# A change to a kernel

A Trainium2 kernel in Tile for eight cores. Each change is traced through the code before it is run; then its result is given, and at the end why.

## The inputs

From the reference program:

~~~python
D_MODEL = 1024
BATCH = 1
SEQ = 4096
DEPTH = 1
HEAD_DIM = 64
MIX_WIDTH = D_MODEL
ATTN_WIDTH = MIX_WIDTH // 2
ATTN_Q_HEADS = ATTN_WIDTH // HEAD_DIM
ATTN_KV_HEADS = 2
KV_WIDTH = ATTN_KV_HEADS * HEAD_DIM
WINDOW = 128
ATTN_BLOCK = 128
RWKV_WIDTH = MIX_WIDTH // 4
RWKV_HEADS = RWKV_WIDTH // HEAD_DIM
DECAY_LORA = 64
ICLR_LORA = 64
RWKV_LN_EPS = 64e-5
GLA_VAL_WIDTH = MIX_WIDTH // 4
GLA_HEADS = 4
GLA_VAL_DIM = GLA_VAL_WIDTH // GLA_HEADS
GLA_KEY_WIDTH = GLA_VAL_WIDTH // 2
GLA_KEY_DIM = GLA_KEY_WIDTH // GLA_HEADS
GLA_GATE_LORA = 16
GLA_GATE_NORMALIZER = 16.0
GLA_CHUNK = 64
IN_SPLITS = (ATTN_WIDTH, KV_WIDTH, KV_WIDTH, ATTN_WIDTH,
             3 * RWKV_WIDTH, RWKV_WIDTH,
             GLA_KEY_WIDTH, GLA_KEY_WIDTH, GLA_VAL_WIDTH, GLA_VAL_WIDTH)
IN_WIDTH = 2 * ATTN_WIDTH + 2 * KV_WIDTH + 4 * RWKV_WIDTH + 2 * GLA_KEY_WIDTH + 2 * GLA_VAL_WIDTH
NORM_EPS = 1e-6
kernel_name = "hybrid_swa_rwkv7_gla_parallel_heads"
~~~

The reference program's inputs, by name, type and shape, before any split over the cores:

~~~text
x: bfloat16 [1, 4096, 1024]
c: bfloat16 [1, 1024]
ada_w: bfloat16 [1, 1024, 3072]
ada_b: bfloat16 [1, 3072]
norm_pre: bfloat16 [1, 1024]
norm_post: bfloat16 [1, 1024]
w_in: bfloat16 [1, 1024, 3072]
w_out: bfloat16 [1, 1024, 1024]
attn_sinks: bfloat16 [1, 8]
rwkv_mu_rkv: bfloat16 [1, 768]
rwkv_mu_w: bfloat16 [1, 1024]
rwkv_mu_a: bfloat16 [1, 1024]
rwkv_w0: bfloat16 [1, 256]
rwkv_w1: bfloat16 [1, 1024, 64]
rwkv_w2: bfloat16 [1, 64, 256]
rwkv_a0: bfloat16 [1, 256]
rwkv_a1: bfloat16 [1, 1024, 64]
rwkv_a2: bfloat16 [1, 64, 256]
rwkv_k_k: bfloat16 [1, 256]
rwkv_k_a: bfloat16 [1, 256]
rwkv_r_k: bfloat16 [1, 4, 64]
rwkv_ln_w: bfloat16 [1, 256]
rwkv_ln_b: bfloat16 [1, 256]
gla_gk1: bfloat16 [1, 1024, 16]
gla_gk2: bfloat16 [1, 16, 128]
gla_gk_b: bfloat16 [1, 128]
gla_norm_w: bfloat16 [1, 64]
~~~

## The kernel

This version passes the check below. Parts that the changes do not touch are left out, as marked.

~~~python
import numpy as np
import ml_dtypes
from concourse import mybir, bass
from concourse.libnrt import (
    PhysicalAddress,
    get_dma_mask_from_physical,
    logical_to_physical_core_id,
)
BF = mybir.dt.bfloat16
F32 = mybir.dt.float32
U16 = mybir.dt.uint16
A = mybir.AluOpType
AF = mybir.ActivationFunctionType
AX = mybir.AxisListType
GROUPS = [list(range(8))]
ALL = ("core_a", "core_b", "hbm")
NP_BF = ml_dtypes.bfloat16
def input_shard_spec():
    return {"ada_w": (None, None, ALL), "ada_b": (None, ALL)}
def _constants():
    t = np.arange(128)
    ident = np.eye(128)
# ... lines 23 to 72 left out
def _per_core():
    tab = np.zeros((8, 128, 12), np.float32)
    for c in range(8):
        tab[c, :, 0] = 1.0 if c > 0 else 0.0
        for j in range(1, 8):
            tab[c, :, j] = 1.0 if j == c else 0.0
    return tab
def kernel(tc, ins, outs, dbg=None):
# ... lines 81 to 92 left out
    V, S, P, PE = nc.vector, nc.scalar, nc.gpsimd, nc.tensor
# ... lines 94 to 98 left out
    ):
        S.preload_act_table_set("natural_log_exp_and_others")
        rot = [0]
        def bank(tag):
            if tag == "pB":
                rot[0] ^= 1
                tag = f"t{rot[0]}"
            return gr.tile([128, 512], F32, name=tag, tag=tag, bufs=2 if tag == "pA" else 1)
        def pair(p):
            if p == 2:
                return bank("t0"), bank("t1")
            if p == 3:
                return bank("pA"), bank("pA")
            return bank(f"w{p}a"), bank(f"w{p}b")
        def after(later, earlier):
            tc.add_manual_dep(later.ins, earlier.ins.name, mybir.DependencyInfo(mybir.DependencyClass.NoSync, mybir.DependencyReason.DATA), reason="table order")
# ... lines 115 to 118 left out
        def sb(shape, dt, name, pool=ap):
            return pool.tile(shape, dt, name=name, tag=share.get(name, name))
# ... lines 121 to 125 left out
        def C(name):
            o, n = offs[name]
            return cst[:, o : o + n]
        arena = sb([128, 29696], BF, "arena", wp)
        W = {}
# ... lines 131 to 134 left out
        def win(k, col, n):
            for (lo, hi), t in W.items():
                if lo <= col and col + n <= hi:
                    return t[:, k, col - lo : col - lo + n]
# ... lines 139 to 141 left out
        TK = w_out_f[:, 0:4096].rearrange("p (a i n) -> p a i n", a=2, i=4)
        X = w_out_f[:, 4096:6144].rearrange("p (a i e n) -> p a i e n", a=2, i=4, e=2)
        GS = arena[:, 24576:28672].rearrange("p (a i n) -> p a i n", a=2, i=4)
# ... lines 145 to 183 left out
        def load_w(lo, hi, eng):
            for (a, b), t in W.items():
                if a <= lo and hi <= b:
                    return eng.dma_start(out=t[:, :, lo - a : hi - a], in_=w_src[:, :, lo:hi])
# ... lines 188 to 193 left out
        Z = sb([128, 2, 8, 4, 64], BF, "Z")
# ... lines 195 to 226 left out
        Q = nc.sync
        gate_dma = Q.dma_start(out=gk1[:], in_=ins["gla_gk1"][0].rearrange("(k p) n -> p k n", p=128))
        tc.add_manual_dep(gate_dma.ins, mine_inst.ins.name, mybir.DependencyInfo(mybir.DependencyClass.Sync, mybir.DependencyReason.DATA), reason="weights behind the broadcast")
        def load(*a_, **k_):
            d = Q.dma_start(*a_, **k_)
            after(d, gate_dma)
# ... lines 233 to 258 left out
        def par(nm, j=0):
            o, n = rb[nm]
            return pvb[:, o + j : o + j + 1]
        def parn(nm):
            o, n = rb[nm]
            return pvb[:, o : o + n]
# ... lines 265 to 325 left out
        def project(col, n=128, rhs_lo=128, rhs_n=512):
            ps = bank("pA")
            for k in range(8):
                PE.matmul(ps[0:n, 0:rhs_n], win(k, col, n), hT[:, k, rhs_lo : rhs_lo + rhs_n], start=k == 0, stop=k == 7)
            return ps
        lastnle = []
        tanhs = []
        def tanh(o, i_, **kw):
            t = S.activation(o, i_, AF.Tanh, **kw)
            for l_ in lastnle:
                after(t, l_)
            tanhs.append(t)
        def shift_mix(j, o):
            col = 1280 + 128 * j
            ps = project(col)
            hp = bank("w1a")
            for k in range(8):
                PE.matmul(hp[:, 0:1], win(k, col, 128), hT[:, k, 127:128], start=k == 0, stop=k == 7)
            t1 = wk.tile([128, 514], BF, name="t1", tag="t1")
            mu = par("rwkv_mu_rkv", j)
            S.activation(t1[:, 2:514], ps[:], AF.Copy, scale=mu)
            S.activation(t1[:, 1:2], hp[:, 0:1], AF.Copy, scale=mu)
            V.scalar_tensor_tensor(o, ps[:], omu[:, j : j + 1], t1[:, 1:513], A.mult, A.add)
            return o
# ... lines 350 to 359 left out
        def key(p):
# ... lines 361 to 363 left out
            sq = wk.tile([128, 512], BF, name="sq", tag="bA", bufs=3)
# ... lines 365 to 367 left out
            ssk = wk.tile([128, 512], F32, name="ssk", tag="fA")
# ... lines 369 to 371 left out
            rn = wk.tile([128, 512], F32, name="rn", tag="fB")
# ... lines 373 to 390 left out
        rr, vv, rt, at, bt, kt, bonus = [], [], [], [], [], [], []
        def project_rv(p):
            rv.append((shift_mix(0 + p, rrk[:, p, :]), shift_mix(4 + p, sb([128, 512], BF, f"vv{p}")[:])))
        rv = []
        lws = []
        for p in range(2):
            ps = bank("pB")
            PE.matmul(ps[:], w2a[:, 0, 128 * p : 128 * p + 128], lmid[:], start=True, stop=True)
            lw = wk.tile([128, 512], F32, name="lw", tag="fA")
# ... lines 400 to 408 left out
        def prepare(p):
            lw = lws[p]
            bcum = wk.tile([128, 512], F32, name="bcum", tag="fB")
# ... lines 412 to 419 left out
            def chunks(ap_):
                return ap_.rearrange("p (c t) -> p c t", t=64)
# ... lines 422 to 429 left out
            am = wk.tile([128, 512], BF, name="am", tag="bB", bufs=3)
# ... lines 431 to 434 left out
            km = wk.tile([128, 512], BF, name="km", tag="bC", bufs=3)
# ... lines 436 to 439 left out
            rkk = wk.tile([128, 512], BF, name="rkk", tag="rkk")
# ... lines 441 to 448 left out
        def add_bonus(p, rkk):
            ps = bank("pA")
            PE.matmul(ps[:], hblk[:, p, :], rkk[:], start=True, stop=True)
            bo = sb([128, 512], BF, f"bonus{p}")
            V.tensor_mul(bo[:], ps[:], vv[p])
            bonus.append(bo)
        QT = sb([128, 2, 8, 64], BF, "QT")
        MT = sb([128, 2, 8, 128], BF, "MT")
        P.memset(MT[:], 0.0)
        Yl = sb([128, 2, 8, 64], BF, "Yl")
        def chunk_phase(p):
# ... lines 460 to 467 left out
            UA = wk.tile([128, 4, 2, 2, 64], BF, name="UA", tag=f"UA{p}", bufs=1)
            Tt = wk.tile([128, 4, 2, 64], BF, name="Tt", tag=f"Tt{p}", bufs=1)
            AkV = wk.tile([128, 4, 2, 64], BF, name="AkV", tag=f"AkV{p}", bufs=1)
            def tview(t):
                return t[:].rearrange("p (i e t) -> p i e t", i=4, e=2)
# ... lines 473 to 520 left out
            for c in range(2):
                qm, dy = (b_[:].rearrange("p (i n) -> p i n", i=4) for b_ in pair(p))
                sl = slice(64 * c, 64 * c + 64)
                for i in range(4):
                    for e in range(2):
                        es = slice(64 * e, 64 * e + 64)
                        W_ = X[sl, p, i, e, 0:64]
# ... lines 528 to 563 left out
        gab = wk.tile([128, 512], F32, name="gab", tag="fA")
# ... lines 565 to 573 left out
        gd = wk.tile([128, 512], F32, name="gd", tag="fB")[:].rearrange("p (i t) -> p i t", t=128)
        V.tensor_tensor(gd, gb4, gb4[:, :, 63:64].to_broadcast([128, 4, 128]), A.subtract)
        V.tensor_scalar(gd, gd, 80.0, -80.0, A.min, A.max)
        gep = wk.tile([128, 512], BF, name="gep", tag="t1")
        gem = wk.tile([128, 512], BF, name="gem", tag="t1")
# ... lines 579 to 598 left out
        def q_proj(g):
            ps = project(128 * g)
            for e in range(2):
                S.activation(q_aug[0:64, 2 * g + e, :], ps[64 * e : 64 * e + 64, :], AF.Copy, scale=0.125)
# ... lines 603 to 648 left out
        def exchange(dst, src):
            with tc.collective(replica_groups=GROUPS, shared_outs=[dst], sems=1) as cc:
                inc = cc.remote_dma_broadcast_einops(dst, src[:], remote_sem=cc.sems[0], repeat="R p f -> S p R f")
                cc.wait_inc(cc.sems[0], inc, acquire=[dst])
# ... lines 653 to 656 left out
        def texp(*a_, **k_):
            t = S.activation(*a_, **k_)
            after(t, table[0])
            exps.append(t)
        def attend(i, g, cur, prv):
            for h4 in range(4):
                lq = q_aug[:, 4 * g + h4, 128 * i : 128 * i + 128]
                hs_ = slice(128 * h4, 128 * h4 + 128)
                PE.matmul(prv[:, hs_], lq, k_aug[:, g, 128 * i : 128 * i + 128], start=True, stop=True)
                PE.matmul(cur[:, hs_], lq, k_aug[:, g, 128 * i + 128 : 128 * i + 256], start=True, stop=True)
            V.copy_predicated(cur[:].rearrange("p (h t) -> p h t", h=4), prevm[:].unsqueeze(1).to_broadcast([128, 4, 128]), prv[:].rearrange("p (h t) -> p h t", h=4))
            nm = wk.tile([128, 4], F32, name="nm", tag="nm", bufs=4)
            V.tensor_reduce(nm[:], cur[:].rearrange("p (h t) -> p h t", h=4), AX.X, A.max)
            skg = sinks[:, 4 * g : 4 * g + 4]
            V.scalar_tensor_tensor(nm[:], nm[:], -1.0, nsinks[:, 4 * g : 4 * g + 4], A.mult, A.min)
            es_ = wk.tile([128, 4], F32, name="es", tag="es", bufs=4)
            V.tensor_tensor(es_[:], skg, nm[:], A.add)
            texp(es_[:], es_[:], AF.Exp)
            rs = wk.tile([128, 4], F32, name="rs", tag="rs", bufs=4)
            Pm = wk.tile([128, 512], BF, name="Pm", tag="bA", bufs=3)[:].rearrange("p (h t) -> p h t", h=4)
            for h4 in range(4):
                hs_ = slice(128 * h4, 128 * h4 + 128)
                texp(Pm[:, h4, :], cur[:, hs_], AF.Exp, bias=nm[:, h4 : h4 + 1], accum_out=rs[:, h4 : h4 + 1])
            def rest():
                V.tensor_tensor(rs[:], rs[:], es_[:], A.add)
                V.reciprocal(rs[:], rs[:])
                dg = wk.tile([128, 512], BF, name="dg", tag="bC", bufs=3)[:].rearrange("p (h t) -> p h t", h=4)
                pt = cur
                for h4 in range(4):
                    hs_ = slice(128 * h4, 128 * h4 + 128)
                    V.tensor_scalar_mul(dg[:, h4, :], C("ident"), rs[:, h4 : h4 + 1])
                    PE.matmul(pt[:, hs_], Pm[:, h4, :], dg[:, h4, :], start=True, stop=True)
                PT = wk.tile([128, 4, 128], BF, name="PT", tag="PT")
                S.copy(PT[:].rearrange("p h t -> p (h t)"), pt[:])
                PTc = wk.tile([128, 512], BF, name="PTc", tag="bB", bufs=3)[:].rearrange("p (h t) -> p h t", h=4)
                V.tensor_tensor(PTc, PT[:], C("causal_t").unsqueeze(1).to_broadcast([128, 4, 128]), A.mult)
                op = cur
                for e in range(2):
                    o = op[64 * e : 64 * e + 64, 0:256]
                    PE.matmul(o, Va[:, i, 64 * g : 64 * g + 64], PT[:, e::2, :], start=True, stop=False)
                    PE.matmul(o, dV[:, i, 64 * g : 64 * g + 64], PTc[:, e::2, :], start=False, stop=True)
                S.copy(att[:, 2 * g : 2 * g + 2, 128 * i : 128 * i + 128], op[:, 0:256].rearrange("p (u t) -> p u t", u=2))
            return rest
        epsr = sb([128, 1], F32, "epsr")
        V.memset(epsr[:], 64e-5)
        epsg = sb([128, 1], F32, "epsg")
        V.memset(epsg[:], 1e-5)
        Hall = arena[:, 27520:28416].rearrange("p (j n) -> p j n", j=7)
        def fold_rwkv():
            ps = bank("t1")
            V.tensor_copy(Hall[:, 0, :].rearrange("p (u n) -> p u n", u=2), xa_r[:, 0, :].rearrange("p (u n) -> p u n", u=2)[:, :, 128:192])
            for j in range(1, 7):
                for p in range(2):
                    o = ps[:, 256 * p + 64 * (j % 4) : 256 * p + 64 * (j % 4) + 64]
                    PE.matmul(o, xa[p][:, j, 0:128], Hall[:, j - 1, 64 * p : 64 * p + 64], start=True, stop=True)
                    V.tensor_tensor(Hall[:, j, 64 * p : 64 * p + 64], o, xa[p][:, j, 128:192], A.add)
            ps = bank("t1")
            for j in range(7):
                PE.matmul(ps[:, 0:128], idt[:, j, :], Hall[:, j, :], start=j == 0, stop=j == 6)
            for e in range(2):
                es = slice(64 * e, 64 * e + 64)
                V.tensor_copy(SinBD[es, :, es], ps[es, 0:128].rearrange("p (u n) -> p u n", u=2))
        def head_norm(m, h, yb, mb):
            yp, mp = bank(yb), bank(mb)
            cols = slice(256 * h, 256 * h + 256)
            for u in range(2):
                o = yp[:, 256 * u : 256 * u + 256]
                if m == 0:
                    PE.matmul(o, SinBD[:, u, :], GT[u][:, cols], start=True, stop=False)
                    PE.matmul(o, C("ident"), Yloc[u][:, cols], start=False, stop=True)
                else:
                    PE.matmul(o, SgBD[:, 128 * u : 128 * u + 128], qg[:, cols], start=True, stop=False)
                    PE.matmul(o, C("ident"), Gloc[:, u, cols], start=False, stop=True)
            yr = wk.tile([128, 1024], BF, name="yr", tag=f"UA{m}", bufs=1)
            ysq, ri = yr[:, 0:512], yr[:, 512:1024]
            S.activation(ysq, yp[:], AF.Square)
            PE.matmul(mp[:], C("mean_blk"), ysq, start=True, stop=True)
            lr = wk.tile([128, 512], F32, name="lr", tag="fB")
            texp(lr[:], mp[:], AF.Ln, bias=epsg[:] if m else epsr[:])
            texp(ri, lr[:], AF.Exp, scale=-0.5)
            if m:
                V.scalar_tensor_tensor(un[:, 2:4, cols], yp[:].rearrange("p (u n) -> p u n", u=2), hln[:, 4:5], ri.rearrange("p (u n) -> p u n", u=2), A.mult, A.mult)
            else:
                for u in range(2):
                    us = slice(256 * u, 256 * u + 256)
                    V.scalar_tensor_tensor(un[:, u, cols], yp[:, us], hln[:, u : u + 1], ri[:, us], A.mult, A.mult)
                    V.scalar_tensor_tensor(un[:, u, cols], un[:, u, cols], hln[:, 2 + u : 3 + u], bonus[u][:, cols], A.add, A.add)
        GT, Yloc = [], []
        for p in range(2):
            gp, yp = pair(2)
            for ch in range(8):
                for e in range(2):
                    es = slice(64 * e, 64 * e + 64)
                    cs = slice(64 * ch, 64 * ch + 64)
                    PE.matmul(gp[es, cs], Pst[es, p, ch, 0:64], QT[es, p, ch, :], start=True, stop=True)
                    PE.matmul(yp[es, cs], Pst[es, p, ch, 64:128], QT[es, p, ch, :], start=True, stop=True)
            g_ = sb([128, 512], BF, f"GT{p}")
            S.copy(g_[:], gp[:])
            y_ = sb([128, 512], BF, f"Yloc{p}")
            V.tensor_tensor(y_[:], yp[:], Yl[:, p, :, :].rearrange("p c t -> p (c t)"), A.add)
            GT.append(g_)
            Yloc.append(y_)
        un = sb([128, 4, 512], BF, "un")
        ps = project(2304)
        gq = sb([128, 512], BF, "gq")
        S.activation(gq[:], ps[:], AF.Copy, scale=float(32.0**-0.5))
        ps_k = project(2432)
        gkt = sb([128, 512], BF, "gkt")
        S.copy(gkt[:], ps_k[:])
        Vg = sb([128, 4, 256], BF, "Vg")
        for i in range(4):
            ps = bank("pA")
            for k in range(8):
                PE.matmul(ps[:, 0:256], hT[:, k, 128 + 128 * i : 256 + 128 * i], win(k, 2560, 256), start=k == 0, stop=k == 7)
            S.copy(Vg[:, i, :], ps[:, 0:256])
        pv00 = attend(0, 0, bank("w0a"), bank("w1b"))
        pv00()
        pv10 = attend(1, 0, bank("w1a"), bank("w1b"))
        pv10()
        pv01 = attend(0, 1, bank("w0b"), bank("w1b"))
        V.tensor_mul(gkt[:], gkt[:], gem[:])
        for h in range(4):
            hs_ = slice(32 * h, 32 * h + 32)
            eng = V if h % 2 == 0 else P
            eng.tensor_mul(Zq[hs_, :, h, :], gq[hs_, :].rearrange("p (i t) -> p i t", t=128), gep[hs_, :].rearrange("p (i t) -> p i t", t=128))
        qg = sb([128, 512], BF, "qg")
        V.tensor_mul(qg[:], gq[:], gef[:])
        ktok = sb([128, 4, 128], BF, "ktok")
        ps_t = bank("pB")
        for i in range(4):
            tok = slice(128 * i, 128 * i + 128)
            PE.matmul(ps_t[:, tok], gkt[:, tok], C("ident"), start=True, stop=True)
        S.copy(ktok[:].rearrange("p i t -> p (i t)"), ps_t[:])
        for i in range(4):
            tok = slice(128 * i, 128 * i + 128)
            ps = bank("pB")
            PE.matmul(ps[:], gkt[:, tok], Zq[:, i, :, :].rearrange("p h t -> p (h t)"), start=True, stop=True)
            graw = wk.tile([128, 512], BF, name="graw", tag=("Tt0", "AkV0", "Tt1", "AkV1")[i], bufs=1)
            S.copy(graw[:], ps[:])
            P.tensor_tensor(Gat[:, i, :].rearrange("p (h t) -> p h t", h=4), graw[:].rearrange("p (h t) -> p h t", h=4), C("causal_t").unsqueeze(1).to_broadcast([128, 4, 128]), A.mult)
        Rst = sb([128, 5, 64], BF, "Rst")
        Rf = sb([128, 64], F32, "Rf")
        for i in range(4):
            ps = bank("pB")
            for h in range(4):
                PE.matmul(ps[32 * h : 32 * h + 32, 0:64], ktok[:, i, 32 * h : 32 * h + 32], Vg[:, i, 64 * h : 64 * h + 64], start=True, stop=True, tile_position=(0, 32 * h))
            nxt = gde[:, i + 1 : i + 2]
            if i == 0:
                V.tensor_scalar_mul(Rf[:], ps[:, 0:64], nxt)
            else:
                V.tensor_tensor(Rf[:], ps[:, 0:64], Rf[:], A.add)
                V.tensor_scalar_mul(Rf[:], Rf[:], nxt)
            V.tensor_copy(Rst[:, i + 1, :], Rf[:])
        V.tensor_copy(xchg_g[:, 0:64], Rf[:])
        V.tensor_copy(xchg_g[:, 64:65], gde[:, 5:6])
        V.memset(xchg_g[:, 65:66], 0.0)
        Gloc = arena[:, 28672:29696].rearrange("p (u n) -> p u n", u=2)
        for u in range(2):
            ps = bank("pB")
            for i in range(4):
                for e in range(2):
                    h = 2 * u + e
                    o = ps[64 * e : 64 * e + 64, 128 * i : 128 * i + 128]
                    PE.matmul(o, Vg[:, i, 64 * h : 64 * h + 64], Gat[:, i, 128 * h : 128 * h + 128], start=True, stop=i == 0)
                    if i > 0:
                        PE.matmul(o, Rst[:, i, :], Zq[:, i, h, :], start=False, stop=True)
            S.copy(Gloc[:, u, :], ps[:])
        pv01()
        exchange(xa_g, xchg_g)
        pv11 = attend(1, 1, bank("w0a"), bank("w1b"))
        nc.sync.dma_start(out=w_out[:], in_=ins["w_out"][0].rearrange("(k p) n -> p k n", p=128))
        xr = Z[:].rearrange("p a c z t -> p (a c z t)").rearrange("p (i d) -> p i d", i=4)
        nc.sync.dma_start(out=xr, in_=x[0, bass.ds(pid * 512, 512), :].rearrange("(i p) d -> p i d", p=128))
        ot = xr
        sga = sb([128, 4, 512], BF, "sga")
        sgr = sb([128, 2, 512], BF, "sgr")
        sgg = sb([128, 2, 512], BF, "sgg")
        ng = [0]
        sgt = sb([128, 2, 512], BF, "sgt")
        def gate(col, dst, u, h):
            ps = bank("pA")
            for v in range(2):
                for k in range(8):
                    PE.matmul(ps[:, 256 * v : 256 * v + 256], win(k, col + 128 * v, 128), hT[:, k, 128 + 256 * h : 384 + 256 * h], start=k == 0, stop=k == 7)
            ng[0] ^= 1
            e_ = arena[:, 25472 + 1024 * ng[0] : 26496 + 1024 * ng[0]].bitcast(F32)
            S.activation(e_, ps[:], AF.Exp, scale=-1.0)
            sg = sgt[:, ng[0], :].rearrange("p (v n) -> p v n", v=2)
            S.activation(e_, e_, AF.Ln, bias=1.0)
            S.activation(sgt[:, ng[0], :], e_, AF.Exp, scale=-1.0)
            o = dst[:, u : u + 2, 256 * h : 256 * h + 256]
            V.tensor_copy(o, ps[:].rearrange("p (v n) -> p v n", v=2))
            V.tensor_tensor(o, o, sg, A.mult)
        Sg = sb([128, 64], F32, "Sg")
        Sga = sb([128, 64], F32, "Sga")
        gDr = sb([128, 8], F32, "gDr")
        def fold_gla():
            gm = arena[:, 6144:7040].bitcast(F32).rearrange("p (n j) -> p n j", j=7)
            gsc = arena[:, 7040:7936].bitcast(F32).rearrange("p (n j) -> p n j", j=7)
            pass
            P.tensor_copy(gDr[:, 0:7], xa_g[:, 0:7, 64])
            P.memset(gDr[:, 0:1], 0.0)
            P.tensor_copy(gm, xa_g[:, 0:7, 0:64].rearrange("p j n -> p n j"))
            gdb = arena[:, 7936:8832].bitcast(F32).rearrange("p (n j) -> p n j", j=7)
            P.tensor_copy(gdb, gDr[:, 0:7].unsqueeze(1).to_broadcast([128, 64, 7]))
            V.tensor_tensor_scan(gsc.rearrange("p n j -> p (n j)"), gdb.rearrange("p n j -> p (n j)"), gm.rearrange("p n j -> p (n j)"), 0.0, A.mult, A.add)
            V.tensor_tensor(gsc, gsc, tab[:, 1:8].unsqueeze(1).to_broadcast([128, 64, 7]), A.mult)
            V.tensor_reduce(Sga[:], gsc, AX.X, A.add)
            for h in range(4):
                hs_ = slice(32 * h, 32 * h + 32)
                P.tensor_copy(SgBD[hs_, 64 * h : 64 * h + 64], Sga[hs_, :])
        pv11()
        def apply_gates(i, eng):
            cols = slice(128 * i, 128 * i + 128)
            for t, dst in ((sga, att[:, :, cols]), (sgr, un[:, 0:2, cols]), (sgg, un[:, 2:4, cols])):
                eng.tensor_mul(dst, dst, t[:, :, cols])
        jk = sb([128, 512], BF, "jk")
        def finish(i, pr, on_act):
            banks = [bank(b_) for b_ in pr]
            tok = slice(128 * i, 128 * i + 128)
            yps = []
            s2 = wk.tile([128, 2], F32, name="s2", tag="s2")
            def proj(hf, ks):
                for k in ks:
                    PE.matmul(banks[hf][:], att[:, k, tok] if k < 4 else un[:, k - 4, tok], w_out[:, k, 512 * hf : 512 * hf + 512], start=k == 0, stop=k == 7)
            if i < 2:
                for ks in (range(4), range(4, 6), range(6, 8)):
                    proj(0, ks)
                    proj(1, ks)
            for hf in range(2):
                ps = banks[hf]
                if i >= 2:
                    proj(hf, range(8))
                S.activation(jk[:], ps[:], AF.Square, accum_out=s2[:, hf : hf + 1])
                o1 = wk.tile([128, 512], BF, name="o1", tag="o1", bufs=2)
                yps.append(o1)
                if on_act:
                    continue
                V.tensor_tensor(o1[:], ps[:], gg_row[:, 512 * hf : 512 * hf + 512], A.mult)
            s1 = wk.tile([128, 1], F32, name="s1", tag="s1")
            V.tensor_tensor(s1[:], s2[:, 0:1], s2[:, 1:2], A.add)
            texp(s1[:], s1[:], AF.Ln, scale=1.0 / 1024, bias=eps6[:])
            texp(s1[:], s1[:], AF.Exp, scale=-0.5)
            for hf in range(2):
                fs = slice(512 * hf, 512 * hf + 512)
                if on_act:
                    S.activation(yps[hf][:], banks[hf][:], AF.Copy, scale=s1[:])
                    V.tensor_mul(yps[hf][:], yps[hf][:], gg_row[:, fs])
                    V.tensor_add(ot[:, i, fs], yps[hf][:], xr[:, i, fs])
                    continue
                V.scalar_tensor_tensor(ot[:, i, fs], yps[hf][:], s1[:], xr[:, i, fs], A.mult, A.add)
        fold_rwkv()
        gate(2048, sgr, 0, 1)
        gate(2048, sgr, 0, 0)
        gate(2816, sgg, 0, 0)
        gate(768, sga, 0, 0)
        fold_gla()
        gate(1024, sga, 2, 0)
        gg = sb([128, 8], F32, "gg")
        V.tensor_mul(gg[:], ada[:, 16:24], parn("norm_post"))
        gg_hi = sb([128, 8], BF, "gg_hi")
        gg_lo = sb([128, 8], BF, "gg_lo")
        V.tensor_copy(gg_hi[:], gg[:])
        V.tensor_sub(gg_lo[:], gg[:], gg_hi[:])
        gg_row = sb([128, 1024], BF, "gg_row")
        for hf in range(2):
            ps = bank("pA")
            for k in range(4):
                kk = 4 * hf + k
                PE.matmul(ps[:, 128 * k : 128 * k + 128], gg_hi[:, kk : kk + 1].to_broadcast([128, 128]), C("ident"), start=True, stop=False)
                PE.matmul(ps[:, 128 * k : 128 * k + 128], gg_lo[:, kk : kk + 1].to_broadcast([128, 128]), C("ident"), start=False, stop=True)
            S.copy(gg_row[:, 512 * hf : 512 * hf + 512], ps[:])
        pv20 = attend(2, 0, bank("w0b"), bank("w1b"))
        pv20()
        gate(2816, sgg, 0, 1)
        gate(768, sga, 0, 1)
        head_norm(0, 0, "t0", "pA")
        gate(1024, sga, 2, 1)
        head_norm(1, 0, "t1", "pA")
        pv21 = attend(2, 1, bank("w1a"), bank("w1b"))
        pv21()
        apply_gates(0, V)
        finish(0, ('w0a', 'w0b'), False)
        head_norm(0, 1, "t0", "pA")
        apply_gates(1, V)
        finish(1, ('w1a', 'w1b'), False)
        pv30 = attend(3, 0, bank("w1a"), bank("w1b"))
        pv30()
        pv31 = attend(3, 1, bank("w1b"), bank("t0"))
        pv31()
        head_norm(1, 1, "t1", "pA")
        apply_gates(2, V)
        finish(2, ('pA', 'pA'), False)
        apply_gates(3, V)
        finish(3, ('w1a', 'w1b'), False)
        tc.no_sync_barrier()
        parts = ((0, 0, 512), (0, 512, 1024), (1, 0, 1024), (2, 0, 1024), (3, 0, 512), (3, 512, 1024))
        recv = [arena[:, 7168 * i : 7168 * i + 7168].rearrange("p (r d) -> p r d", r=7) for i in range(4)]
        out_v = out[0].rearrange("(r i p) d -> i p r d", r=8, p=128)
        with tc.collective(replica_groups=GROUPS, shared_outs=recv, sems=len(parts)) as cc:
            for arm in tc.SwitchCoreId([mybir.EngineType.Pool], n=256):
                r = arm.logical % 8
                base = arm.logical - r
                dst = logical_to_physical_core_id(base, arm.node_id_4)
                to = PhysicalAddress.from_phys(dst)
                def mask(q):
                    return get_dma_mask_from_physical(logical_to_physical_core_id(base + q, arm.node_id_4), dst)
                if r:
                    for q, (i, lo, hi) in enumerate(parts):
                        cc.remote_dma(recv[i][:, r - 1, lo:hi], ot[:, i, lo:hi], remote_sem=cc.sems[q], pid=to.pnc, routing_id=arm.pa.rid, dma_engine_mask=mask(r))
                else:
                    cc.wait_entry_barrier(synchronizes=recv)
                    n = sum(bin(mask(q)).count("1") for q in range(1, 8))
                    for q, (i, lo, hi) in enumerate(parts):
                        cc.wait_inc(cc.sems[q], n, acquire=[recv[i][:, :, lo:hi]])
            for i, lo, hi in parts:
                nc.sync.dma_start(out=out_v[i][:, 0, lo:hi], in_=ot[:, i, lo:hi], cond=(pid == 0), cond_hint=True)
                nc.sync.dma_start(out=out_v[i][:, 1:8, lo:hi], in_=recv[i][:, :, lo:hi], cond=(pid == 0), cond_hint=True)
~~~

## The check

Each version is built for the chip and then run in the instruction-level simulator with its race detector on. The run must end, and the outputs must be finite and agree with the reference within bounds. A version can fail by a data race, a semaphore race, a deadlock, NaN or inf, wrong values, a read of memory that it has not written, or a refusal by the build. The simulator fills memory that was never written with NaN and refuses most reads of bytes that still belong to an earlier tile. Tile gives a tile its slot at its first write; tiles of one tag take their slots in the order in which the code first writes them, while other ready work may be reordered; a deadlock over slots is found when the kernel is built.

## Change 1, to the kernel above

~~~diff
--- before.py
+++ after.py
@@ -865,7 +865,6 @@
             for h in range(4):
                 hs_ = slice(32 * h, 32 * h + 32)
                 P.tensor_copy(SgBD[hs_, 64 * h : 64 * h + 64], Sga[hs_, :])
-        pv11()
         def apply_gates(i, eng):
             cols = slice(128 * i, 128 * i + 128)
             for t, dst in ((sga, att[:, :, cols]), (sgr, un[:, 0:2, cols]), (sgg, un[:, 2:4, cols])):
@@ -905,9 +904,10 @@
                     V.tensor_add(ot[:, i, fs], yps[hf][:], xr[:, i, fs])
                     continue
                 V.scalar_tensor_tensor(ot[:, i, fs], yps[hf][:], s1[:], xr[:, i, fs], A.mult, A.add)
-        fold_rwkv()
+        pv11()
         gate(2048, sgr, 0, 1)
         gate(2048, sgr, 0, 0)
+        fold_rwkv()
         gate(2816, sgg, 0, 0)
         gate(768, sga, 0, 0)
         fold_gla()
@@ -934,7 +934,6 @@
         gate(1024, sga, 2, 1)
         head_norm(1, 0, "t1", "pA")
         pv21 = attend(2, 1, bank("w1a"), bank("w1b"))
-        pv21()
         apply_gates(0, V)
         finish(0, ('w0a', 'w0b'), False)
         head_norm(0, 1, "t0", "pA")
@@ -942,10 +941,11 @@
         finish(1, ('w1a', 'w1b'), False)
         pv30 = attend(3, 0, bank("w1a"), bank("w1b"))
         pv30()
+        pv21()
         pv31 = attend(3, 1, bank("w1b"), bank("t0"))
         pv31()
         head_norm(1, 1, "t1", "pA")
-        apply_gates(2, V)
+        apply_gates(2, P)
         finish(2, ('pA', 'pA'), False)
         apply_gates(3, V)
         finish(3, ('w1a', 'w1b'), False)
~~~

### Trace

1. The diff, hunk by hunk.
 - `pv11()` leaves its place after `fold_gla`'s definition. It touches PSUM tag `w0a` and SBUF tags `bC`, `PT`, `bB`.
 - `pv11()` now stands where `fold_rwkv()` stood, and `fold_rwkv()` (tag `t1`, `Hall`, `SinBD`) follows two `gate` calls (tag `pA`, `sgr`).
 - `pv21()` leaves its place before `apply_gates(0, V)`. It touches the `w1a` tile of `attend(2, 1, ...)`.
 - `pv21()` now stands after `pv30()`.
 - `apply_gates(2, P)` replaces `apply_gates(2, V)`, on `att`, `un`, `sga`, `sgr`, `sgg`.

2. `pv11` first. Its `cur` is `bank("w0a")`, taken before the output-weight load. Which later tile takes `w0a`? Only `finish(0, ('w0a', 'w0b'), False)`. Both the old and the new call of `pv11()` precede it. Between the two call sites only definitions and the allocation of `jk` stand, so the call itself hardly moves. This closes.

3. `fold_rwkv` after two gates. `Hall` is arena columns 27520 to 28416. The gate scratch is `25472 + 1024 * ng[0]`: the first trip has ng=1 and takes 26496 to 27520, the second has ng=0 and takes 25472 to 26496. The upper end 27520 only touches the start of `Hall`. The banks are `pA` against `t1`. `SinBD` is first read after this point in `head_norm(0, 0, "t0", "pA")`, still later than the fold. No stale read arises here.

4. `apply_gates(2, P)` runs `tensor_mul` on `att`, `un` and the gate tiles, all made with `sb(...)` or slices of such tiles in bf16. Of the memories, the Trainium skill's GPSIMD page forbids that engine only PSUM, and no operand is in PSUM. The readers in `finish(2, ...)` get their wait from Tile. The operand move is legal.

5. Now the deferred `pv21`. `pv21 = attend(2, 1, bank("w1a"), bank("w1b"))` binds `cur` to a `w1a` tile; call it A. `bank` gives every tag except `pA` `bufs=1`, so `w1a` has one slot. In `rest`, A is written again by `PE.matmul(pt[:, hs_], ...)` and `PE.matmul(o, ...)`, and last read by `S.copy(att[:, 2 * g ...], op[:, 0:256]...)`. A is therefore released only after `pv21()`'s last copy.

6. The next `w1a` tiles in code order are B, in `finish(1, ('w1a', 'w1b'), False)`, and C, in `pv30 = attend(3, 0, bank("w1a"), bank("w1b"))`. B's first write is `proj(0, range(4))`, which needs the slot of A. C's first write is the score matmul into `cur`, which needs the slot of B. So C waits for B, B waits for A's release, and A waits for `pv21()`.

7. Could `pv21()` simply be scheduled early, since its code order is later but its data are ready? Its inputs `rs`, `es_`, `Pm` and A come from `attend(2, 1)`, so data alone would permit it. Its new tiles decide: `dg` has tag `bC`, `PT` has tag `PT`, `PTc` has tag `bB`. Tiles of one tag are first written in code order. `pv30()` is now called before `pv21()`, so the `dg` of `pv30` is first written before the `dg` of `pv21`, and likewise for `PT`.

8. What does the `dg` of `pv30` need? `V.tensor_scalar_mul(dg[:, h4, :], C("ident"), rs[:, h4 : h4 + 1])` reads `rs`, filled by `texp(Pm[:, h4, :], cur[:, hs_], AF.Exp, ..., accum_out=...)`, which reads C. The ring is: `dg` of `pv21` behind `dg` of `pv30`; that behind the scores in C; C behind B; B behind the release of A; A behind the matmuls of `pv21` that read its own `dg`. Extra buffers in `bC` (three) do not break it, since order of first write, not space, holds it. The unprinted buffer count of `PT` does not matter either.

9. Was the ring there before? `pv21()` came before `finish(1)` and `pv30()`, so A was released before B was written, and its `dg` preceded that of `pv30`. The `w1b` half stays harmless: `prv` of `attend(2, 1)` ends with `copy_predicated` inside `attend`.

10. Weighing: hunks 1, 2 and 5 show no fault on the printed lines. The deferral of `pv21()` past two later owners of the single `w1a` slot, and past `pv30()`, closes a wait cycle on every schedule that keeps tag order. The forecast is a deadlock over slots, found while the kernel is built, before any value is computed.

Verdict before the run: it deadlocks (chance of passing: 3 in 100).

### Result

The version deadlocked.

~~~text
concourse.bass_interp.DeadlockException: Deadlock detected!
Tile w1a_2653 (needed by I-2656, InstMatmult from kernel.py::880) is waiting for a slot of tag 'w1a' (without tag= or offset=, a tile's tag is its name) of pool 'gr' (bufs=1); all of that tag's slots are held by w1a_2577.
Tile w1b_2685 (needed by I-2686, InstMatmult from kernel.py::665) is waiting for a slot of tag 'w1b' (without tag= or offset=, a tile's tag is its name) of pool 'gr' (bufs=1); all of that tag's slots are held by w1b_2654.
If the tiles on a line above must be live at the same time, raise bufs= for their tag or give some of them another tag.
Core 0, ins I-2657, InstMatmult from kernel.py::880 deadlocked waiting for instruction I-2656, InstMatmult from kernel.py::880 to start in instruction I-2657
Core 0, ins I-2658, InstMatmult from kernel.py::880 deadlocked waiting for instruction I-2657, InstMatmult from kernel.py::880 to start in instruction I-2658
Core 0, ins I-2672, InstActivation from kernel.py::889 deadlocked waiting for instruction I-2669, InstMatmult from kernel.py::880 to complete in instruction I-2672
Core 0, ins I-2674, InstTensorTensor from kernel.py::894 deadlocked waiting for instruction I-2672, InstActivation from kernel.py::889 to complete in instruction I-2674
Core 0, ins I-2675, InstActivation from kernel.py::889 deadlocked waiting for instruction I-2672, InstActivatio
~~~

## Trying a fix

Steps 5 to 8 found it. `w1a_2577` is tile A of `attend(2, 1, ...)`; `w1a_2653` is B, for `finish(1, ...)` at line 880. `w1b_2685`, wanted at 665, waits behind `w1b_2654`. `pv21()` must precede `finish(1, ...)`, which still leaves it deferred. The message is cut.

~~~diff
--- before.py
+++ after.py
@@ -939,8 +939,8 @@
         head_norm(0, 1, "t0", "pA")
         apply_gates(1, V)
+        pv21()
         finish(1, ('w1a', 'w1b'), False)
         pv30 = attend(3, 0, bank("w1a"), bank("w1b"))
         pv30()
-        pv21()
         pv31 = attend(3, 1, bank("w1b"), bank("t0"))
         pv31()
~~~

A is now released before `finish(1, ...)` writes its `w1a` tile, and the `dg` and `PT` of `pv21` again precede those of `pv30`, so both parts of the ring open. Between `attend(2, 1, ...)` and the new call, the printed lines take only `w0a`, `w0b`, `t0` and `pA` in PSUM. The moved `fold_rwkv()` and the Pool gating of block 2 stay; a fault there could rest on left-out lines. Chance of passing: 91 in 100.

The patched version passed the check.

The pass confirms that the slot ring is open, and the patch cures the fault; the patched version was not run on a chip. "`pv21()` must precede `finish(1, ...)`" says too much: `finish(1)` writes no tile of `bC`, `PT` or `bB`, so by the code a call before `pv30()` would do. The patch gives up the deferral past `finish(1)` and `pv30()`. The moved `fold_rwkv()` and the Pool gating passed along with it.

## Why change 1 failed

The check's rule on slots decides: tiles of one tag are first written in the order of the code, while other ready work may be reordered. A late call may therefore run early, unless its own new tiles stand behind those of a call that waits for the bank it holds.

Before the change, `pv21()` stood ahead of both `finish(1, ...)` and `pv30()`. Neither the bank nor the order of `dg`, `PT` and `PTc` then made it wait for them.

On a chip. The build stops while the instructions are being ordered, so no program exists and nothing reaches a chip.

The trace in hindsight. The forecast of the trace was right. Steps 7 and 8 decided it: the order of first writes of `dg` closes the ring, and the late release of `w1a` alone would not.

Step 9 is false in "The `w1b` half stays harmless". The `prv` of `attend(2, 1)` is indeed released early, but the message shows a wait for `w1b` too: the ring also runs through the `w1b` tile of `finish(1)`, for which the `prv` of `attend(3, 0)` waits. Step 10 speaks of "hunks 1, 2 and 5" where the diff has four hunks; the last one holds both the new `pv21()` call and `apply_gates(2, P)`.

Step 4 rests partly on a guess, as the declaration of `att` is left out. `apply_gates(2, P)` remains in the patched version, which settles that doubt for this check. The moves of `pv11()` and `fold_rwkv()` remain too, and the printed part of the message names neither.

To carry over. When a deferred call that frees a slot of a full tag, such as a `bufs=1` PSUM bank, is moved, check whether it now follows a call that writes one of its other tags first and itself needs a slot behind the held one. Being called after the next owner of the bank is not by itself fatal if its work can be scheduled earlier.
